# A change to a kernel

A Trainium2 kernel in raw Bass. Each change is traced through the code before it is run; then its result is given, and at the end why.

## The inputs

From the reference program:

~~~python
D_MODEL = 1024
BATCH = 1
SEQ = 512
DEPTH = 1
DEC_BATCH = 8
DEC_SEQ = 1
PAST_LEN = 4096
PAGE_SIZE = 128
W_SCONV = D_MODEL
K_SCONV = 3
W_CCONV = D_MODEL
K_CCONV = 31
D_IN_ALL = 3 * W_SCONV + 2 * W_CCONV + 2 * D_MODEL
N_EXPERTS = 64
TOP_K = 8
N_GROUPS = 8
TOPK_GROUPS = 4
D_EXPERT = D_MODEL // 4
D_SHARED = D_EXPERT
ROUTED_SCALE = 2.5
RMS_EPS = 1e-6
LN_EPS = 1e-5
kernel_name = "hybrid_gconv_conformer_moe_step"
_drawn_inputs = setup_inputs
def setup_inputs(seed: int = 0) -> dict:
    key = jax.random.key(seed)
    ks = list(jax.random.split(key, 40))
    nrm = lambda k, shape, s: jax.random.normal(k, shape, jnp.float32) * s
    L, D, E, F = DEPTH, D_MODEL, N_EXPERTS, D_EXPERT
    return {
        'x_prompt': nrm(ks[0], (BATCH, SEQ, D), 1.0),
        'x_sample': nrm(ks[1], (DEC_BATCH, DEC_SEQ, D), 1.0),
        'state_sconv': nrm(ks[2], (L, DEC_BATCH, K_SCONV - 1, W_SCONV), 1.0),
        'state_cconv': nrm(ks[3], (L, DEC_BATCH, K_CCONV - 1, W_CCONV), 0.5),
        'c_prompt': nrm(ks[4], (BATCH, D), 1.0),
        'c_sample': nrm(ks[5], (DEC_BATCH, D), 1.0),
        'w_ada': nrm(ks[6], (L, D, 6 * D), 0.5 * D ** -0.5),
        'b_ada': nrm(ks[7], (L, 6 * D), 0.02),
        'g_pre1': 1.0 + nrm(ks[8], (L, D), 0.02),
        'g_post1': 1.0 + nrm(ks[9], (L, D), 0.02),
        'g_pre2': 1.0 + nrm(ks[10], (L, D), 0.02),
        'g_post2': 1.0 + nrm(ks[11], (L, D), 0.02),
        'w_in': nrm(ks[12], (L, D, D_IN_ALL), D ** -0.5),
        'w_sconv': nrm(ks[13], (L, K_SCONV, W_SCONV), K_SCONV ** -0.5),
        'w_out_a': nrm(ks[14], (L, W_SCONV, D), W_SCONV ** -0.5),
        'w_cconv': nrm(ks[15], (L, K_CCONV, W_CCONV), K_CCONV ** -0.5),
        'b_cconv': nrm(ks[16], (L, W_CCONV), 0.02),
        'ln_g': 1.0 + nrm(ks[17], (L, W_CCONV), 0.02),
        'ln_b': nrm(ks[18], (L, W_CCONV), 0.02),
        'w_out_b': nrm(ks[19], (L, W_CCONV, D), W_CCONV ** -0.5),
        'b_out_b': nrm(ks[20], (L, D), 0.02),
        'w_o': nrm(ks[21], (L, D, D), D ** -0.5),
        'w_router': nrm(ks[22], (L, D, E), D ** -0.5),
        'e_bias': nrm(ks[23], (L, E), 0.01),
        'w1': nrm(ks[24], (L, E, D, F), D ** -0.5),
        'w3': nrm(ks[25], (L, E, D, F), D ** -0.5),
        'w2': nrm(ks[26], (L, E, F, D), F ** -0.5),
        'ws1': nrm(ks[27], (L, D, D_SHARED), D ** -0.5),
        'ws3': nrm(ks[28], (L, D, D_SHARED), D ** -0.5),
        'ws2': nrm(ks[29], (L, D_SHARED, D), D_SHARED ** -0.5),
    }
def setup_inputs(seed=0):
    import zlib
    import numpy as np
    out = dict(_drawn_inputs(seed))
    spreads = {}
    factors = {'g_post1': 3.122, 'g_post2': 8.0, 'ln_g': 5.758}
    for name, (base, spread) in spreads.items():
        noise = np.random.default_rng([zlib.crc32(name.encode()), seed]).standard_normal(out[name].shape)
        drawn = base * np.exp(spread * noise) if base else spread * noise
        out[name] = __import__('jax').numpy.asarray(drawn.astype(out[name].dtype))
    for name, factor in factors.items():
        out[name] = (out[name] * factor).astype(out[name].dtype)
    return out
~~~

## The kernel

This version passes the check below. Parts that the changes do not touch are left out, as marked.

~~~python
from contextlib import ExitStack
import concourse.bass as bass
from concourse import mybir
F32 = mybir.dt.float32
F32R = mybir.dt.float32r
F16 = mybir.dt.float16
I32 = mybir.dt.int32
U32 = mybir.dt.uint32
ALU = mybir.AluOpType
ACT = mybir.ActivationFunctionType
AX = mybir.AxisListType
ds = bass.ds
P = 128
# ... lines 14 to 23 left out
):
    D = x_prompt.shape[2]
    NP = x_prompt.shape[1]
# ... lines 27 to 29 left out
    C = D // P
    KS, KC = w_sconv.shape[1], w_cconv.shape[1]
    E, FE = w1.shape[1], w1.shape[3]
    TT = (T + P - 1) // P
    LAST = T - (TT - 1) * P
    TOPK, NG, TOPG = 8, 8, 4
    EG = E // NG
    NSEQ = NS + 1
    STRIP = P // 2
    STRIPS = (T * TOPK + E * (STRIP - 1)) // STRIP
    STEPS = (STRIPS + 3) // 4 * 2
    JOBS = STEPS + 2
    FT = FE // P
# ... lines 43 to 47 left out
    with ctx:
# ... lines 49 to 86 left out
        xT, hT, cv, va, mT = (region(n) for n in range(5))
# ... lines 88 to 107 left out
        RE = TT * E
# ... lines 109 to 112 left out
        eq, eqm = (xflat[:, o + n * TOPK * E:o + (n + 1) * TOPK * E].rearrange("p (k e) -> p k e", k=TOPK) for n in range(2))
# ... lines 114 to 118 left out
        sel, selm, repl = (xflat[:, o + n * RE:o + (n + 1) * RE].rearrange("p (i e) -> p i e", i=TT) for n in range(3))
# ... lines 120 to 133 left out
        ident = sb("ident", [P, P])
# ... lines 135 to 142 left out
        eactT = parts(("eactT", 256, F32))[0][:, :].rearrange("p (f s) -> p f s", f=2)
        vecs = sb("vecs", [P, NV])
        ada = sb("ada", [P, 6, C, NSEQ])
        sb("act_split_end", [P, 1024 - NV - 6 * C * NSEQ])
        ada4 = ada[:, :, :, :].rearrange("p a c s -> p (a c s)")[:, 2 * C * NSEQ:].rearrange("p (j n) -> p j n", j=C)
        stB = act5[:, 4 * R + 2 * D:4 * R + 2 * D + C * NS * (KC - 1)].rearrange("p (c n) -> p c n", c=C)
        assert 2 * D + C * NS * (KC - 1) <= R
        wide_n = [KC - 1 + NP, NS * KC, KS - 1 + NP, NS * KS, NS * KC]
# ... lines 151 to 160 left out
        rs = sb("rs", [P, T])
        tail = sb("tail", [P, C, 48])
        sflat = scr[:, :, :].rearrange("p n t -> p (n t)")
        one_of = act5[:, 2 * R + TT * D:2 * R + (2 * TT + 1) * D]
# ... lines 165 to 171 stand in the diff
        fold2 = tail[:, :, :].rearrange("p c n -> p (c n)")[:, 256:256 + E]
        w13 = [w6[:, a:a + 4096].rearrange("p (m n) -> p m n", m=2) for a in slot_at]
        w2raw = [w6[:, a + 4096:a + 6144].rearrange("p (k n) -> p k n", k=FT) for a in slot_at]
        ws13 = ring[:, 0, 0:4096].rearrange("p (m n) -> p m n", m=2)
        tailrows = rflat[0:48, ROWS0:ROWS0 + D]
        s1 = sb("s1", [P, C, NSEQ])
        smp = sb("smp", [P, C, NS])
        ebias = sb("ebias", [P, E])
        iot = sb("iot", [P, P])
        tokp1 = sb("tokp1", [P, TT])
# ... lines 182 to 185 left out
        mask16 = sb("mask16", [P, TT, E], F16)
        def s8(n):
            return sm[:, n, :].rearrange("p (i k) -> p i k", k=8)
        gates = sb("gates", [P, TT, TOPK])
        idxT = sb("idxT", [P, JOBS], I32)
        rowT = sb("rowT", [P, JOBS], I32)
        table = sb("table", [1, 5, E], I32)
        first_at, steps_of, used_by, half_of, few = (table[:, n, :] for n in range(5))
# ... lines 194 to 196 left out
        ps = ctx.enter_context(nc.psum_tensor("ps", [P, 8, 512], F32))
# ... lines 198 to 208 left out
        dve_step = sem("dve_step")
        pool_step = sem("pool_step")
        names = ("w_hi w_lo ada_row arow_done ada_T h_dve va_hi_act va_lo_pool h_lo_dve cv_lo_dve m_lo_dve sg_done ain_done acs_done abs_done glu_done ada2_done u_done v_done va_done "
                 "pa_chain pool_chain "
                 "vecs_pe vecs_act cT_pe cT_act xT_pe xT_act xs_pe xs_act xsq_act xstat_pe xrt_act stB_pe stB_act csilu_act "
                 "s1_dve xn_dve h_act h_s_dve tails_pe tailrows_act p2_dve g2_pe G2_act "
# ... lines 215 to 221 stand in the diff
        S = {n: sem(n) for n in names}
        rows_out = [sem(f"rows_out{b}") for b in range(2)]
        xg_in = sem("xg_in")
        y_out = [sem(f"y_out{b}") for b in range(2)]
# ... lines 226 to 229 left out
        def flat(ap):
            return ap.rearrange("p c t -> p (c t)")
# ... lines 232 to 234 left out
        def _(sp):
# ... lines 236 to 241 left out
            def passed():
                sp.sem_inc(S["passed"], 1)
            with sp.Fori(0, C // 2) as it:
                def ada_chunk(s):
                    chunk = sp.snap(it * 1024 + (s * 512 + 2 * D), min_val=2 * D, max_val=6 * D - 512)
# ... lines 247 to 250 left out
                for jj in range(2):
                    j = it * 2 + jj
                    for i, a in enumerate((4, 3, 0, 2, 1, 5, 6)):
# ... lines 254 to 256 left out
                        passed()
# ... lines 258 to 278 left out
                sp.dma_start(w2raw[slot],
                             w2[0, ds(e, 1), :, :].rearrange("a (k p) n -> p (a k) n", p=P)).then_inc(w2_in[slot], 16)
            for e in range(3):
# ... lines 282 to 287 stand in the diff
            sp.wait_ge(rows_out[0], 16 * 3)
            sp.wait_ge(rows_out[1], 16 * 2)
            up_weights(4, 5)
            down_weights(4, 5)
            sp.wait_ge(S["sh_mm"], 2 * FT)
# ... lines 293 to 295 left out
            def refill(e, before, u):
                slot = (u + 1) % DEEP
                steps = sp.value_load(used_by[0:1, ds(before, 1)], min_val=1, max_val=STEPS)
                sp.wait_ge(S["ex3"], steps)
                passed()
                up_weights(e, slot)
                sp.wait_ge(S["ex_y"], steps + 1)
                passed()
# ... lines 304 to 310 left out
            steps = sp.value_load(used_by[0:1, E - 4:E - 3], min_val=1, max_val=STEPS)
            sp.wait_ge(S["ex_y"], steps + 1)
            passed()
            sp.dma_start(x1back[:, 0:TT - 1, :], x1_dram[0:NP, :].rearrange("(i p) d -> p i d", p=P)).then_inc(spill, 16)
            sp.dma_start(x1back[0:LAST, TT - 1, :], x1_dram[NP:T, :]).then_inc(spill, 16)
            steps = sp.value_load(used_by[0:1, E - 3:E - 2], min_val=1, max_val=STEPS)
            sp.wait_ge(S["ex_y"], steps + 1)
# ... lines 318 to 348 left out
        def _(pool):
            n_step = [0]
            def link(ins):
                n_step[0] += 1
                ins.then_inc(pool_step, 1)
                pool.wait_ge(pool_step, n_step[0])
            for n in ("glu_done", "u_done", "va_done", "acs_done", "abs_done", "ain_done", "ada2_done", "v_done",
                      "m_done", "t_cp", "ex_yd", "ex_y"):
                pool.sem_inc(S[n], 1)
            pool.sem_inc(S["w_lo"], NU)
            pool.sem_inc(S["g_done"], 2)
            pool.sem_inc(S["m_chain"], 4)
            pool.sem_inc(S["yb_free"], 3)
# ... lines 362 to 389 left out
            pool.tensor_scalar(valid[:, :], tokp1[:, :], T + 0.5, None, ALU.is_lt).then_inc(consts, 1)
            pool.wait_ge(S["vecs_act"], 1)
            def split_lo(n, raw_slot, b):
                pool.wait_ge(S["w_hi"], n + 1)
                pool.tensor_tensor(wsplit[:, b, 1], raw[raw_slot], wsplit[:, b, 0], ALU.subtract).then_inc(S["w_lo"], 1)
# ... lines 395 to 398 left out
            def va_rest(c):
                pool.wait_ge(S["va_hi_act"], c + 1)
                pool.tensor_tensor(va_lo[:, c, :], va[:, c, :], va_hi[:, c, :], ALU.subtract).then_inc(S["va_lo_pool"], 1)
            split_lo(0, 0, 0)
            split_lo(1, 1, 1)
            with pool.Fori(0, C // 2) as it:
                for jj in range(2):
                    j = it * 2 + jj
                    for i in range(NU):
                        f = NU * jj + i
                        split_lo(it * 14 + (f + 2), (i + 2) % NU, f % 2)
                        if i == 3:
# ... lines 411 to 413 left out
                            pool.tensor_tensor(up[:, KS - 1:], acs[:, 0:NP], ain[:, 0:NP], ALU.mult).then_inc(S["pool_chain"], 1)
                            pool.tensor_tensor(us[:, :, KS - 1], acs[:, NP:T], ain[:, NP:T], ALU.mult).then_inc(S["pool_chain"], 1)
# ... lines 416 to 419 left out
                            pool.tensor_copy(tail[:, ds(j, 1), 38:40].rearrange("p a n -> p (a n)"), up[:, NP:NP + 2]).then_inc(S["pool_chain"], 1)
# ... lines 421 to 424 left out
                        if jj == 1 and i in (2, 3, 4, 6):
                            with pool.If(it > C // 2 - 2):
                                for c in {2: (0, 1), 3: (2, 3), 4: (4, 5), 6: (6, 7)}[i]:
                                    va_rest(c)
            for n in range(58, 80):
                split_lo(n, (n - 56) % 4, n % 2)
# ... lines 431 to 437 stand in the diff
            last_row, last_y = pool.alloc_register("last_row"), pool.alloc_register("last_y")
            pool.reg_mov(last_row, T - 1)
            pool.reg_mov(last_y, T * TOPK - 1)
            def wait_here():
                pool.sem_inc(S["passed"], 1)
            def gather(p, u):
                pool.tensor_copy(gidx[:, u:u + 1], idxT[:, ds(p, 1)]).then_inc(S["gcopy"], 1)
                pool.wait_ge(S["gcopy"], p + 1)
                wait_here()
                pool.indirect_dma_start(out=xg, out_offset=None, in_=h2_rows,
                                        in_offset=bass.IndirectOffsetOnAxis(ap=gidx[:, u:u + 1], axis=0),
                                        bounds_check=last_row, oob_is_err=False).then_inc(xg_in, 16)
            def scatter(p, u):
                pool.wait_ge(S["ex_yd"], p + 3)
                pool.tensor_copy(sidx[:, u:u + 1], rowT[:, ds(p, 1)]).then_inc(S["scopy"], 1)
                pool.wait_ge(S["scopy"], p + 1)
                wait_here()
                pool.indirect_dma_start(out=y_rows, out_offset=bass.IndirectOffsetOnAxis(ap=sidx[:, u:u + 1], axis=0),
                                        in_=yb[:, u, :], in_offset=None,
                                        bounds_check=last_y, oob_is_err=False).then_inc(y_out[u], 16)
            def rows_gone(u, gone):
                pool.wait_ge(y_out[u], gone)
                pool.sem_inc(S["yb_free"], 1)
            def step(it, u, gone, first=False):
                p = it * 2 + u
                pool.wait_ge(S["exT"], p * 2 + 2)
                gather(p + 1, 1 - u)
                if not first or it > 0:
                    scatter(p - 2, u)
                if not first or p > 2:
                    rows_gone(1 - u, gone + 16 * u)
            gather(0, 0)
            shared_gated(1)
            pool.wait_ge(S["table_dve"], 1)
            more = pool.value_load(few[0:1, 1:2], min_val=E // 4 - 2, max_val=STEPS // 2 - 2)
            for it in range(2):
                for u in range(2):
                    step(it, u, 0, True)
# ... lines 476 to 487 stand in the diff
            def mark(ins, name):
                ins.then_inc(S[name], 1)
            act.dma_start(c_tok[0:1, :], c_prompt).then_inc(crow_in, 16)
# ... lines 491 to 508 left out
            act.dma_start(ebias[:, :], e_bias.to_broadcast([P, E])).then_inc(late_in, 16)
            for c in range(C):
                act.wait_ge(S["xT_pe"], c + 1)
                mark(act.activation(xT[:, c, 0:NP], ps[:, c % 4, 0:NP], ACT.Copy), "xT_act")
# ... lines 513 to 530 left out
            def split_hi(raw_slot, b, loads):
                act.wait_ge(w_raw[raw_slot], loads)
                act.activation(wsplit[:, b, 0], raw[raw_slot], ACT.Copy).then_inc(S["w_hi"], 1)
# ... lines 534 to 545 left out
            def va_split(c):
                act.wait_ge(S["va_done"], c + 2)
                act.activation(va_hi[:, c, :], va[:, c, :], ACT.Copy).then_inc(S["va_hi_act"], 1)
# ... lines 549 to 552 left out
            def ada_rows(row, before):
                act.wait_ge(S["ada_row"], row)
                act.wait_ge(S["ada_T"], before)
                act.activation(arow[:, 0:512], ps[:, 4, :], ACT.Copy).then_inc(S["arow_done"], 1)
            with act.Fori(0, C // 2) as it:
                for jj in range(2):
                    j = it * 2 + jj
                    for i in range(NU):
                        f = NU * jj + i
                        bank = 2 * (f % 2)
# ... lines 563 to 601 left out
            def silu(j):
                act.wait_ge(S["ln_dve"], j + 1)
                for dst in (s_hi, cv):
                    ins = act.activation(dst[:, j, :], cv[:, j, :], ACT.Silu, bias=vecs[:, V_LB + j:V_LB + j + 1],
                                         scale=vecs[:, V_LG + j:V_LG + j + 1])
# ... lines 607 to 642 left out
            for j in range(C):
# ... lines 644 to 647 left out
                for h, (a, b) in enumerate(half):
                    ins = act.activation(tT[:, j, a:b], ps[:, q + h, 0:HT], ACT.Copy)
# ... lines 650 to 664 left out
            def x1_rows(i):
                n, b = (P if i < TT - 1 else LAST), (0, 2, 6, 0, 2)[i]
                act.wait_ge(S["x1t_T"], i + 1)
                act.activation(x1tok[0:n, i, :], ps[0:n, b:b + 2, :].rearrange("p b n -> p (b n)"), ACT.Copy).then_inc(S["x1t_done"], 1)
                act.wait_ge(S["x1t_done"], i + 1)
# ... lines 670 to 676 stand in the diff
            act.wait_ge(S["logits_pe"], 1)
            for h, (a, b) in enumerate(half):
                mark(act.activation(sg[:, a:b], ps[:, 4 + h, 0:HT], ACT.Copy), "lt_act")
            act.wait_ge(S["logits_pe"], 2)
# ... lines 681 to 683 left out
            preload(ACT.Silu)
            for i in range(3, TT):
                n = P if i < TT - 1 else LAST
                act.wait_ge(S["x1t_dve"], i - 2)
                act.dma_start(x1_dram[i * P:i * P + n, :], x1tok[0:n, i, :]).then_inc(spill, 16)
            def h2_rows_out(i):
# ... lines 690 to 693 left out
                act.activation(hx[0:n, i % 2, :], ps[0:n, 4:6, :].rearrange("p b n -> p (b n)"), ACT.Copy).then_inc(S["hx_done"], 1)
                act.wait_ge(S["hx_done"], i + 1)
                act.dma_start(h2_rows[i * P:i * P + n, :], hx[0:n, i % 2, :]).then_inc(rows_out[i % 2], 16)
            def shared_gate(f):
                act.wait_ge(S["sh_mm"], 2 * f + 1)
                if f == 1:
                    act.wait_ge(S["sh_act"], 1)
                for h, (a, b) in enumerate(half):
                    ins = act.activation(sg[:, a:b], ps[:, h, 0:HT], ACT.Silu)
                ins.then_inc(S["sh_ev"], 1)
            def shared_value(f):
                act.wait_ge(S["sh_mm"], 2 * f + 2)
                for h, (a, b) in enumerate(half):
                    ins = act.activation(rs[:, a:b], ps[:, 2 + h, 0:HT], ACT.Copy)
                ins.then_inc(S["sh_ev"], 1)
            h2_rows_out(0)
            h2_rows_out(1)
# ... lines 711 to 718 stand in the diff
                act.wait_ge(S["exT"], done)
                act.activation(flat(xe[:, 0:4, :]), ps[:, 0, :], ACT.Copy).then_inc(S["xe_act"], 1)
            def evict(p, u):
                act.wait_ge(S["ex_y"], p + 1)
                act.wait_ge(S["yb_free"], p + 1)
                act.activation(yb[:, 1 - u, :], ps[:, 4:6, :].rearrange("p b n -> p (b n)"), ACT.Copy).then_inc(S["ex_yd"], 1)
            first_rows(1)
# ... lines 726 to 741 stand in the diff
            mark(act.activation(G2, ps[:, 0:2, :].rearrange("p b n -> p (b n)"), ACT.Copy), "G2_act")
            mark(act.activation(G2s, ps[0:NS, 2:4, :].rearrange("p b n -> p (b n)"), ACT.Copy), "G2_act")
            def diagonals(n):
                if n >= 3:
                    act.wait_ge(S["stat_mm"], 3 * C + n - 1)
                for k in range(4):
                    ins = act.activation(diag[:, n % 2, k, :], ident[:, :], ACT.Copy, scale=gates[:, order[n], k:k + 1])
# ... lines 749 to 751 left out
            for n in range(TT):
# ... lines 753 to 759 left out
                act.activation(red[0:rows, 2:3], red[0:rows, 1:2], ACT.Sqrt, bias=eps[0:rows, 0:1], scale=1.0 / D).then_inc(S["fin_rt"], 1)
        @block.vector
        def _(dve):
            counts = {}
            def link(ins, name=None, wait=True):
                key = name or "dve_step"
                counts[key] = counts.get(key, 0) + 1
                ins.then_inc(S[name] if name else dve_step, 1)
                if wait:
                    dve.wait_ge(S[name] if name else dve_step, counts[key])
            tt, ts, stt = dve.tensor_tensor, dve.tensor_scalar, dve.scalar_tensor_tensor
            def bc(ap, n):
                return ap.unsqueeze(len(ap.shape)).to_broadcast(list(ap.shape) + [n])
            dve.wait_ge(S["xrt_act"], 2)
            link(dve.reciprocal(rs[:, :], rs[:, :]))
            for c in range(C):
                link(tt(hT[:, c, :], xT[:, c, :], rs[:, :], ALU.mult), "xn_dve", wait=False)
# ... lines 777 to 784 left out
            tt(h_hi[:, :, NP:T], smp[:, :, :], ada[:, 0, :, 1:NSEQ], ALU.add).then_inc(S["h_s_dve"], 1)
            tt(hT[:, :, NP:T], smp[:, :, :], ada[:, 0, :, 1:NSEQ], ALU.add).then_inc(S["h_s_dve"], 1)
            for c in range(C + 2):
                if c < C:
                    ts(hT[:, c, 0:NP], hT[:, c, 0:NP], s1[:, c, 0:1], ada[:, 0, c, 0:1], ALU.mult, ALU.add).then_inc(S["h_dve"], 1)
                if c == 2:
                    dve.wait_ge(S["h_s_dve"], 2)
                if c >= 2:
                    dve.wait_ge(S["h_act"], c - 1)
                    tt(h_lo[:, c - 2, :], hT[:, c - 2, :], h_hi[:, c - 2, :], ALU.subtract).then_inc(S["h_lo_dve"], 1)
# ... lines 795 to 797 left out
            with dve.Fori(0, C // 2) as it:
                for jj in range(2):
# ... lines 800 to 814 left out
                    tt(glus[:, :, KC - 1], ps[:, q + 1, NP - HT:HT], sg[:, NP:T], ALU.mult).then_inc(S["glu_done"], 1)
# ... lines 816 to 822 left out
                    for k in range(2, KC):
# ... lines 824 to 841 left out
                        elif k == 24:
                            dve.tensor_reduce(vv[:, NP:T], tmps[:, :, 0:KS], AX.X, ALU.add).then_inc(S["v_done"], 1)
# ... lines 844 to 854 left out
            tt(ada[:, 5], ada[:, 5], bc(vecs[:, V_POST2:V_POST2 + C], NSEQ), ALU.mult).then_inc(S["p2_dve"], 1)
# ... lines 856 to 860 left out
            def cv_rest(c):
                dve.wait_ge(S["s_act"], c + 1)
                tt(cv_lo[:, c, :], cv[:, c, :], s_hi[:, c, :], ALU.subtract).then_inc(S["cv_lo_dve"], 1)
# ... lines 864 to 871 left out
            for j in range(C):
                link(tt(cv[:, j, :], cv[:, j, :], rs[:, :], ALU.mult), "ln_dve", wait=False)
# ... lines 874 to 883 left out
            with dve.Fori(0, 2) as it:
                for jj in range(4):
# ... lines 886 to 896 left out
                    tt(m_lo[:, ds(j, 1), :].rearrange("p a t -> p (a t)"), mj, hj, ALU.subtract).then_inc(S["m_lo_dve"], 1)
            dve.wait_ge(S["tailrows_act"], 1)
            tt(fold2, ident[:, 0:E], ident[:, E:2 * E], ALU.add).then_inc(S["p2_dve"], 1)
            link(tt(ada[:, 2], ada[:, 2], bc(vecs[:, V_POST1:V_POST1 + C], NSEQ), ALU.mult))
            link(stt(out=s1[:, :, :], in0=ada[:, 4], scalar=1.0, in1=bc(vecs[:, V_PRE2:V_PRE2 + C], NSEQ),
# ... lines 902 to 904 left out
            link(tt(smp[:, :, :], tT[:, :, NP:T], ada[:, 2, :, 1:NSEQ], ALU.mult))
            link(tt(tT[:, :, NP:T], smp[:, :, :], rs[:, NP:T].unsqueeze(1).to_broadcast([P, C, NS]), ALU.mult))
            for c in range(C + 1):
                if c < C:
                    stt(out=tT[:, c, 0:NP], in0=tT[:, c, 0:NP], scalar=ada[:, 2, c, 0:1], in1=rs[:, 0:NP],
# ... lines 910 to 914 left out
            link(dve.reciprocal(rs[:, :], rs[:, :]))
            link(tt(smp[:, :, :], xT[:, :, NP:T], rs[:, NP:T].unsqueeze(1).to_broadcast([P, C, NS]), ALU.mult))
            link(tt(smp[:, :, :], smp[:, :, :], s1[:, :, 1:NSEQ], ALU.mult))
# ... lines 918 to 928 stand in the diff
            strip_i = e64[:, 5, :].bitcast(I32)
            first_strip = red[:, 0:1]
            link(dve.memset(one64, 1.0))
            dve.wait_ge(S["score_s_act"], 2)
            dve.wait_ge(late_in, 32)
            link(tt(sel, score, ebias[:, :].unsqueeze(1).to_broadcast([P, TT, E]), ALU.add))
            gs, g8, gi, gm, gneg, t8, wk8, wsum, wk9, val8 = (s8(n) for n in range(10))
# ... lines 936 to 938 left out
            top = eq
            for i in range(TT):
                for q in range(NG):
                    link(dve.max(out=top[:, q, 8 * i:8 * i + 8], in_=sel[:, i, q * EG:(q + 1) * EG]),
                         wait=(i == TT - 1 and q == NG - 1))
            tops = top[:, :, 0:8 * TT].rearrange("p q (i r) -> p i q r", r=8)
            link(tt(gs, tops[:, :, :, 0], tops[:, :, :, 1], ALU.add))
            for i in range(TT):
                link(dve.max(out=g8[:, i, :], in_=gs[:, i, :]), wait=(i == TT - 1))
            link(dve.memset(g8[:, :, TOPG:8], -2 * NEG))
            for i in range(TT):
                link(dve.match_replace(out=gm[:, i, :], in_to_replace=g8[:, i, :], in_values=gs[:, i, :], imm_value=2 * NEG),
                     wait=(i == TT - 1))
            link(ts(gneg, gm, 1.5 * NEG, NEG, ALU.is_gt, ALU.mult))
            link(tt(selm.rearrange("p i (g q) -> p (i g) q", g=NG), sel.rearrange("p i (g q) -> p (i g) q", g=NG),
                    bc(gneg.rearrange("p i g -> p (i g)"), EG), ALU.add))
            for i in range(TT):
                link(dve.max(out=t8[:, i, :], in_=selm[:, i, :]), wait=(i == TT - 1))
            for i in range(TT):
                link(dve.match_replace(out=repl[:, i, :], in_to_replace=t8[:, i, :], in_values=selm[:, i, :], imm_value=2 * NEG),
                     wait=(i == TT - 1))
            link(stt(out=mask16[:, :, :], in0=repl, scalar=1.5 * NEG, in1=bc(valid[:, :], E), op0=ALU.is_le, op1=ALU.mult), "mask_dve")
            def each(ap):
                return ap.unsqueeze(1).to_broadcast([P, TT, E])
# ... lines 963 to 965 left out
            link(ts(strip_i, cnt_ps, STRIP - 1.0, None, ALU.add))
            link(ts(strip_i, strip_i, 6, None, ALU.logical_shift_right))
            link(ts(strips, strip_i, 1.0, float(STRIP), ALU.max, ALU.mult))
            link(dve.tensor_tensor_scan(out=incl, data0=one64, data1=strips, initial=0.0, op0=ALU.mult, op1=ALU.add))
            link(stt(out=base1, in0=incl, scalar=1.0, in1=strips, op0=ALU.add, op1=ALU.subtract))
            link(tt(tmpr, rank_ps, each(base1), ALU.add))
            link(tt(place_of, tmpr, mask16[:, :, :], ALU.mult))
            for i in range(TT):
                link(dve.max(out=val8[:, i, :], in_=place_of[:, i, :]), wait=(i == TT - 1))
            link(ts(place, val8, -1.0, None, ALU.add))
            link(ts(row_i, place, P - 1, None, ALU.bitwise_and))
            link(dve.tensor_copy(g8, row_i))
# ... lines 978 to 1005 stand in the diff
            turn_of, beyond = strip_i[0:1, :], below[0:1, :]
            first = ps[0:1, 6, 3 * P:4 * P].rearrange("a (p two) -> a p two", two=2)[:, :, 0]
            link(ts(turn_of, first, 1.0, 43.0, ALU.add, ALU.mult))
            link(ts(turn_of, turn_of, 8, None, ALU.logical_shift_right))
            link(stt(out=beyond, in0=turn_of, scalar=-float(DEEP), in1=first, op0=ALU.mult, op1=ALU.add))
            link(ts(one64[0:1, :], beyond, RING - 1.5, 2.0 * R, ALU.is_gt, ALU.mult))
            link(ts(beyond, beyond, 1.0, float(SLOT), ALU.add, ALU.mult))
# ... lines 1013 to 1015 left out
            def token_tile(i, u):
                n = [(0, 3)[u]]
                eight = wsum[:, 1, :]
                def chain(ins, wait=True):
                    n[0] += 1
                    ins.then_inc(S["late_chain"], 1)
                    if wait:
# ... lines 1023 to 1025 left out
                def of_all(ap):
                    return at(ap).unsqueeze(1).to_broadcast([P, TOPK, E])
                if u > 0:
                    dve.wait_ge(S["late_chain"], i * LA + n[0])
                if u == 0:
                    chain(tt(eq, of_all(place_of), bc(at(val8), E), ALU.is_equal))
                    chain(tt(eqm, eq, of_all(score), ALU.mult))
                    chain(dve.tensor_reduce(eight, eqm, AX.X, ALU.add), wait=False)
                else:
                    chain(dve.tensor_reduce(wsum[:, 0, 0:1], eight, AX.X, ALU.add))
                    chain(dve.reciprocal(wsum[:, 0, 1:2], wsum[:, 0, 0:1]))
                    chain(tt(eight, eight, wsum[:, 0, 1:2].to_broadcast([P, TOPK]), ALU.mult))
                    chain(ts(at(gates), eight, ROUTED_SCALE, None, ALU.mult), wait=False)
            def second_rows(done):
                dve.wait_ge(S["exT"], done)
# ... lines 1041 to 1046 stand in the diff
                    with dve.If(it < TT):
                        tile = dve.snap(tile_no, min_val=0, max_val=TT - 1)
# ... lines 1049 to 1058 stand in the diff
                acc = accb[n % 2][0:rows, :]
                if n >= 2:
                    dve.wait_ge(rows_out[n % 2], 16 * (n // 2 + 3 - n % 2))
                if n == 0:
                    dve.wait_ge(smp_in, 48)
                    link(ts(acc, ysmp[0], gates[0:rows, i, 0:1], None, ALU.mult))
                    for k in range(1, TOPK):
                        link(stt(out=acc, in0=ysmp[k], scalar=gates[0:rows, i, k:k + 1], in1=acc, op0=ALU.mult, op1=ALU.add))
                else:
                    b, loads = 2 * ((n - 1) % 2) + 1, 16 * ((n - 1) // 2 + 1)
                    dve.wait_ge(yk_in[b][0], loads)
                    link(ts(acc, yk[b][:, 0, :], gates[:, i, 4:5], None, ALU.mult))
                    for k in range(5, TOPK):
                        if k == 6:
                            dve.wait_ge(yk_in[b][1], loads)
                        link(stt(out=acc, in0=yk[b][:, k - 4, :], scalar=gates[:, i, k:k + 1], in1=acc, op0=ALU.mult, op1=ALU.add))
# ... lines 1075 to 1085 left out
        def _(pe):
            def mark(ins, name):
                ins.then_inc(S[name], 1)
            mm, tr = pe.matmul, pe.transpose
# ... lines 1090 to 1233 left out
            for i in range(TT):
                n = P if i < TT - 1 else LAST
                b = (0, 2, 6, 0, 2)[i]
                if i >= 3:
                    pe.wait_ge(S["x1t_done"], i - 2)
                elif i == 2:
                    pe.wait_ge(S["lrt_act"], 4)
                for c in range(C):
                    ins = tr(ps[0:n, b + c // 4, (c % 4) * P:(c % 4 + 1) * P], xT[:, c, i * P:i * P + n], ident[:, :])
                ins.then_inc(S["x1t_T"], 1)
# ... lines 1244 to 1250 stand in the diff
            mark(ins, "logits_pe")
            pe.wait_ge(S["lt_act"], 2)
            pe.wait_ge(S["x1t_done"], 3)
            pe.wait_ge(S["p2_dve"], 2)
            for i in range(TT):
                n = P if i < TT - 1 else LAST
                ins = mm(ps[0:n, 6, i * E:(i + 1) * E], sg[:, i * P:i * P + n], fold2, start=True, stop=True)
            mark(ins, "logits_pe")
            def h2_T(i):
# ... lines 1260 to 1262 left out
                for c in range(C):
                    ins = tr(ps[0:n, 4 + c // 4, (c % 4) * P:(c % 4 + 1) * P], hT[:, c, i * P:i * P + n], ident[:, :])
                ins.then_inc(S["hx_T"], 1)
            def shared_up(f, m, h):
                w = ws13[:, m].rearrange("p (k n) -> p k n", k=C)[:, :, f * P:(f + 1) * P]
                a, b = half[h]
                for k in range(C):
                    ins = mm(ps[:, 2 * m + h, 0:HT], w[:, k, :], hT[:, k, a:b], start=(k == 0), stop=(k == C - 1))
                if h == 1:
                    ins.then_inc(S["sh_mm"], 1)
            h2_T(0)
            pe.wait_ge(w_late, 16 * C + 32)
            pe.wait_ge(S["x1t_done"], 3)
            pe.wait_ge(S["x1t_dve"], TT - 3)
# ... lines 1277 to 1280 left out
            for i in range(TT):
                for q in range(i):
                    mm(ps[:, 6, i * E:(i + 1) * E], ones16[:, :], mask16[:, q, :], start=(q == 0), stop=False)
                mm(ps[:, 6, i * E:(i + 1) * E], upper[:, :], mask16[:, i, :], start=(i == 0), stop=True)
            for i in range(TT):
                ins = mm(ps[:, 6, RE:RE + E], ones16[:, :], mask16[:, i, :], start=(i == 0), stop=(i == TT - 1))
# ... lines 1287 to 1291 left out
            h2_T(4)
            pe.wait_ge(S["sh_ev"], 1)
            shared_up(1, 0, 0)
# ... lines 1295 to 1300 stand in the diff
            ins.then_inc(S["idx_mm"], 1)
            pe.wait_ge(S["es_dve"], 1)
            mm(ps[0:1, 6, 3 * P:4 * P], red[:, 0:1], ident[:, :], start=True, stop=True).then_inc(S["es_pe"], 1)
            pe.wait_ge(S["sh_ev"], 2)
            shared_up(1, 1, 0)
            shared_up(1, 1, 1)
            pe.wait_ge(S["sh_ev"], 3)
            def rows_T(h):
                v = xg.rearrange("s (m c) -> s c m", c=C)
                for c in range(4 * h, 4 * h + 4):
                    ins = tr(ps[:, h, (c % 4) * P:(c % 4 + 1) * P], v[:, c, :], ident[:, :])
                return ins
            def up_product(bank, w):
                for k in range(C):
                    for a in range(2):
# ... lines 1316 to 1331 stand in the diff
            rows_T(1).then_inc(S["exT"], 1)
            pe.wait_ge(S["sh_ev"], 4)
            pe.wait_ge(S["table_dve"], 1)
            at_step = pe.alloc_register("step_pe")
            pe.reg_mov(at_step, 0)
            def expert(e, u, turn):
                slot = (u + 1) % DEEP
                steps = pe.value_load(steps_of[0:1, ds(e, 1)], min_val=0, max_val=STEPS)
                pe.wait_ge(w_big[slot], turn * 32 + (48 if slot < RING else 32))
                pe.wait_ge(w2_in[slot], turn * 16 + 16)
                with pe.If(steps > 0):
                    with pe.Fori(0, steps) as n:
                        p = pe.snap(at_step, min_val=0, max_val=STEPS - 1)
                        at_slot = pe.value_load(first_at[0:1, ds(p, 1)], min_val=0, max_val=slot_at[DEEP - 1])
                        up = [[t.rearrange("p (k n) -> p k n", k=C)
                               for t in (w6[:, ds(at_slot + m * 2048, 2048)], w13[slot][:, m])] for m in range(2)]
                        down = [w6[:, ds(at_slot + 4096, 2048)].rearrange("p (k n) -> p k n", k=FT), w2raw[slot]]
                        pe.wait_ge(S["xe_act"], p + 1)
                        pe.wait_ge(S["xe_dve"], p + 1)
                        up_product(2, up[0]).then_inc(S["ex1"], 1)
# ... lines 1352 to 1370 stand in the diff
                f = (4, 6, 0, 2, 4)[n]
                for h in range(2):
                    for k in range(FT):
# ... lines 1374 to 1384 stand in the diff
            for h in range(2):
                ins = mm(ps[0:NS, 2 + h, :], ident[0:NSEQ, 1:NSEQ], grow[:, h * 512:(h + 1) * 512], start=True, stop=True)
            mark(ins, "g2_pe")
# ... lines 1388 to 1390 left out
            for n in range(1, TT):
# ... lines 1392 to 1396 left out
                for k in range(4):
                    if k % 2 == 0:
                        pe.wait_ge(yk_in[b][k // 2], loads)
                    for h in range(2):
                        ins = mm(ps[:, f + h, :], diag[:, n % 2, k, :], yk[b][:, k, h * 512:(h + 1) * 512],
# ... lines 1402 to 1424 left out
~~~

## The check

Each version is built for the chip and then run in the instruction-level simulator with its race detector on. The run must end, and the outputs must be finite and agree with the reference within bounds. A version can fail by a data race, a semaphore race, a deadlock, NaN or inf, wrong values, a read of memory that it has not written, or a refusal by the build. The simulator fills memory that was never written with NaN and refuses most reads of bytes that still belong to an earlier tile.

## Change 1, to the kernel above

~~~diff
--- before.py
+++ after.py
@@ -165,7 +165,7 @@
         NA, NB = TOPK * P // 2, TOPK * JOBS
         oneA = one_of[:, 0:TT * NA].bitcast(F16).rearrange("p (i k n) -> p i k n", i=TT, k=TOPK)
         oneB = one_of[:, TT * NA:TT * (NA + NB)].bitcast(F16).rearrange("p (i k a n) -> p i k a n", i=TT, k=TOPK, a=2)
-        oneE = eqm.rearrange("p k e -> p (k e)")[:, 0:NB // 2].bitcast(F16).rearrange("p (k n) -> p k n", k=TOPK)
+        oneEs = [t.rearrange("p k e -> p (k e)")[:, 0:NB // 2].bitcast(F16).rearrange("p (k n) -> p k n", k=TOPK) for t in (eq, eqm)]
         assert TT * (NA + NB) <= TT * D + 160
         xg = sflat[:, 0:D]
         esil, eact = sg[:, 0:256], rs[:, 0:256]
@@ -215,7 +215,7 @@
                  "mean_pe cen_dve lrt_act ln_dve s_act x1_dve x1n_dve h2_act h2_s_dve logits_pe "
                  "lt_act score0_dve score_s_act mask_dve rank_pe idx_dve table_dve late_chain t_dve "
                  "g_done m_done m_chain t_cp stat_mm sqd idx_ab idx_mm hx_T hx_done "
-                 "x1t_T x1t_done x1t_dve sh_mm sh_ev sh_act "
+                 "x1t_T x1t_done x1t_dve h2_dve oneE_dve token_act turn_pool sh_mm sh_ev sh_act "
                  "exT xe_act xe_dve ex1 ex3 ex_sil ex_mul exA ea_act "
                  "ex_y ex_yd gcopy scopy passed yb_free es_dve es_pe y_there "
                  "diag_act yacc fin_sq fin_rt fin_out").split()
@@ -282,6 +282,7 @@
                 up_weights(e, e + 1)
                 down_weights(e, e + 1)
             sp.wait_ge(S["idx_mm"], 1)
+            sp.wait_ge(xg_in, 16)
             sp.wait_ge(spill, 16 * TT)
             up_weights(3, 4)
             down_weights(3, 4)
@@ -431,7 +432,15 @@
             def shared_gated(f):
                 pool.wait_ge(S["sh_ev"], 2 * f + 2)
                 pool.tensor_tensor(scr[:, 2 + f, :], sg[:, :], rs[:, :], ALU.mult).then_inc(S["sh_act"], 1)
+            def turn(i):
+                pool.wait_ge(S["oneE_dve"], i + 1)
+                pool.tensor_tensor(oneB[:, i, :, 1, :], oneEs[i % 2], iot[:, 0:TOPK].unsqueeze(2).to_broadcast([P, TOPK, JOBS]), ALU.mult
+                                   ).then_inc(S["turn_pool"], 1)
+            for i in range(3):
+                turn(i)
             shared_gated(0)
+            for i in range(3, TT):
+                turn(i)
             pool.wait_ge(rows_out[0], 16 * 3)
             pool.wait_ge(rows_out[1], 16 * 2)
             pool.wait_ge(S["idx_dve"], 1)
@@ -476,12 +485,25 @@
             with pool.Fori(0, more) as it:
                 for u in range(2):
                     step(it + 2, u, it * 16 + 16)
-            scatter(more * 2 + 2, 0)
-            rows_gone(1, more * 16 + 16)
-            scatter(more * 2 + 3, 1)
-            for b in range(2):
-                pool.wait_ge(y_out[b], more * 16 + 32)
+            odd = pool.value_load(few[0:1, 3:4], min_val=0, max_val=1)
+            with pool.If(odd > 0):
+                p = more * 2 + 4
+                pool.wait_ge(S["exT"], p * 2 + 2)
+                scatter(p - 2, 0)
+                rows_gone(1, more * 16 + 16)
+                scatter(p - 1, 1)
+                rows_gone(0, more * 16 + 32)
+                scatter(p, 0)
+                pool.wait_ge(y_out[0], more * 16 + 48)
                 wait_here()
+            with pool.If(odd < 1):
+                scatter(more * 2 + 2, 0)
+                rows_gone(1, more * 16 + 16)
+                scatter(more * 2 + 3, 1)
+                pool.wait_ge(y_out[0], more * 16 + 32)
+                wait_here()
+            pool.wait_ge(y_out[1], more * 16 + 32)
+            wait_here()
             pool.sem_inc(S["y_there"], 1)
         @block.scalar
         def _(act):
@@ -670,7 +692,7 @@
                 act.dma_start(x1_dram[i * P:i * P + n, :], x1tok[0:n, i, :]).then_inc(spill, 16)
             for i in range(3):
                 x1_rows(i)
-            for c in range(C):
+            for c in range(C - 2):
                 act.wait_ge(S["x1n_dve"], c + 1)
                 mark(act.activation(hT[:, c, 0:NP], hT[:, c, 0:NP], ACT.Identity, bias=ada[:, 3, c, 0:1],
                                     scale=s1[:, c, 0:1]), "h2_act")
@@ -711,8 +733,15 @@
             shared_gate(0)
             h2_rows_out(2)
             h2_rows_out(3)
+            def token(i):
+                act.wait_ge(S["oneE_dve"], i + 1)
+                act.activation(oneB[:, i, :, 0, :], oneEs[i % 2], ACT.Copy, scale=tokp1[:, i:i + 1]).then_inc(S["token_act"], 1)
+            token(0)
             shared_value(0)
+            token(1)
             h2_rows_out(4)
+            for i in range(2, TT):
+                token(i)
             shared_gate(1)
             shared_value(1)
             def first_rows(done):
@@ -726,16 +755,25 @@
             act.wait_ge(S["sh_act"], 2)
             act.wait_ge(S["table_dve"], 1)
             pairs = act.value_load(few[0:1, 0:1], min_val=E // 4, max_val=STEPS // 2)
+            odd = act.value_load(few[0:1, 3:4], min_val=0, max_val=1)
+            def one_pass(p, u):
+                evict(p, u)
+                act.wait_ge(S["ex1"], p + 1)
+                act.activation(esil, ps[:, 2, 0:256], ACT.Silu).then_inc(S["ex_sil"], 1)
+                for f in range(FT):
+                    act.wait_ge(S["exA"], p * 2 + (f + 1))
+                    act.activation(eactT[:, f, :], ps[:, 6 + f, 0:P], ACT.Copy).then_inc(S["ea_act"], 1)
+                first_rows(p * 2 + 3)
             with act.Fori(0, pairs) as it:
                 for u in range(2):
-                    p = it * 2 + u
-                    evict(p, u)
-                    act.wait_ge(S["ex1"], p + 1)
-                    act.activation(esil, ps[:, 2, 0:256], ACT.Silu).then_inc(S["ex_sil"], 1)
-                    act.wait_ge(S["exA"], p + 1)
-                    act.activation(flat(eactT), ps[:, 6, 0:256], ACT.Copy).then_inc(S["ea_act"], 1)
-                    first_rows(p * 2 + 3)
-            evict(pairs * 2, 0)
+                    one_pass(it * 2 + u, u)
+            with act.If(odd > 0):
+                one_pass(pairs * 2, 0)
+                evict(pairs * 2 + 1, 1)
+                act.sem_inc(S["passed"], 1)
+            with act.If(odd < 1):
+                evict(pairs * 2, 0)
+                act.sem_inc(S["passed"], 1)
             preload(ACT.Sqrt)
             act.wait_ge(S["late_chain"], LA * TT)
             act.wait_ge(S["g2_pe"], 1)
@@ -918,11 +956,13 @@
             link(tt(hT[:, :, NP:T], smp[:, :, :], ada[:, 3, :, 1:NSEQ], ALU.add), "h2_s_dve")
             for c in range(C):
                 link(tt(hT[:, c, 0:NP], xT[:, c, 0:NP], rs[:, 0:NP], ALU.mult), "x1n_dve", wait=False)
+            dve.wait_ge(S["x1n_dve"], C)
+            for c in range(C - 2, C):
+                ts(hT[:, c, 0:NP], hT[:, c, 0:NP], s1[:, c, 0:1], ada[:, 3, c, 0:1], ALU.mult, ALU.add).then_inc(S["h2_dve"], 1)
             for i in range(3, TT):
                 n, b = (P if i < TT - 1 else LAST), (0, 2, 6, 0, 2)[i]
                 dve.wait_ge(S["x1t_T"], i + 1)
                 dve.tensor_copy(x1tok[0:n, i, :], ps[0:n, b:b + 2, :].rearrange("p b n -> p (b n)")).then_inc(S["x1t_dve"], 1)
-            dve.wait_ge(S["x1n_dve"], C)
             dve.wait_ge(S["x1t_T"], TT)
             link(dve.memset(score[:, TT - 1, :], 0.5), "score0_dve")
             strips, incl, base1, one64, below = (e64[:, n, :] for n in range(5))
@@ -978,28 +1018,30 @@
             link(ts(row_i, place, 7, None, ALU.logical_shift_right))
             link(dve.tensor_copy(gi, row_i))
             for i in range(TT):
-                link(tt(oneE, iot[:, 0:JOBS].unsqueeze(1).to_broadcast([P, TOPK, JOBS]), bc(gi[:, i, :], JOBS), ALU.is_equal))
-                ts(oneB[:, i, :, 0, :], oneE, tokp1[:, i:i + 1], None, ALU.mult)
-                link(tt(oneB[:, i, :, 1, :], oneE, bc(iot[:, 0:TOPK], JOBS), ALU.mult), wait=False)
+                if i >= 2:
+                    dve.wait_ge(S["token_act"], i - 1)
+                    dve.wait_ge(S["turn_pool"], i - 1)
+                tt(oneEs[i % 2], iot[:, 0:JOBS].unsqueeze(1).to_broadcast([P, TOPK, JOBS]), bc(gi[:, i, :], JOBS), ALU.is_equal).then_inc(S["oneE_dve"], 1)
                 tt(oneA[:, i], iot[:, :].unsqueeze(1).to_broadcast([P, TOPK, P]), bc(g8[:, i, :], P), ALU.is_equal).then_inc(S["idx_ab"], 1)
-                dve.wait_ge(dve_step, counts["dve_step"])
             link(ts(below, incl, 1.0 / STRIP, slotid[:, 0:1], ALU.mult, ALU.is_le))
             link(dve.tensor_reduce(first_strip, below, AX.X, ALU.add))
             link(ts(first_strip, first_strip, E - 1.0, None, ALU.min), "es_dve")
             dve.wait_ge(S["idx_mm"], 1)
             link(ts(idxT[:, :], ps[:, 7, 0:JOBS], -1.0, None, ALU.add), "idx_dve")
-            unused = eq.rearrange("p k e -> p (k e)")[:, 0:JOBS]
+            unused = repl[:, 0, 0:JOBS] if JOBS <= E else sel.rearrange("p i e -> p (i e)")[:, 0:JOBS]
             link(ts(unused, ps[:, 7, 0:JOBS], 0.5, 1e6, ALU.is_lt, ALU.mult), wait=False)
             link(ts(half_of, incl[0:1, :], 1.0 / STRIP, None, ALU.mult), wait=False)
             link(ts(used_by, incl[0:1, :], 1.0 / STRIP, 1.0, ALU.mult, ALU.add), wait=False)
-            link(ts(few, incl[0:1, E - 1:E].to_broadcast([1, E]), 1.0 / STRIP, 3.0, ALU.mult, ALU.add))
+            link(ts(few, incl[0:1, E - 1:E].to_broadcast([1, E]), 1.0 / STRIP, 1.0, ALU.mult, ALU.add))
             link(ts(half_of, half_of, 1, None, ALU.logical_shift_right), wait=False)
             link(ts(used_by, used_by, 1, None, ALU.logical_shift_right), wait=False)
-            link(ts(few, few, 2, None, ALU.logical_shift_right))
+            link(ts(few, few, 1, None, ALU.logical_shift_right))
+            link(ts(few[:, 0:2], few[:, 0:2], 1, None, ALU.logical_shift_right))
+            link(ts(few[:, 3:4], few[:, 3:4], 1, None, ALU.bitwise_and), wait=False)
             link(ts(few[:, 1:2], few[:, 1:2], -2.0, None, ALU.add), wait=False)
             link(dve.tensor_copy(steps_of[:, 0:1], half_of[:, 0:1]), wait=False)
             link(tt(steps_of[:, 1:E - 1], half_of[:, 1:E - 1], half_of[:, 0:E - 2], ALU.subtract), wait=False)
-            link(stt(out=steps_of[:, E - 1:E], in0=few[:, 0:1], scalar=2.0, in1=half_of[:, E - 2:E - 1], op0=ALU.mult, op1=ALU.subtract), wait=False)
+            link(tt(steps_of[:, E - 1:E], few[:, 2:3], half_of[:, E - 2:E - 1], ALU.subtract), wait=False)
             link(stt(out=unused, in0=ps[:, 7, 0:JOBS], scalar=float(TOPK), in1=unused, op0=ALU.mult, op1=ALU.add))
             link(stt(out=rowT[:, :], in0=ps[:, 7, JOBS:2 * JOBS], scalar=-float(TOPK), in1=unused, op0=ALU.add, op1=ALU.add), wait=False)
             dve.wait_ge(S["es_pe"], 1)
@@ -1041,6 +1083,14 @@
                 dve.tensor_copy(flat(xe[:, 4:8, :]), ps[:, 1, :]).then_inc(S["xe_dve"], 1)
             second_rows(2)
             pairs = dve.value_load(few[0:1, 0:1], min_val=E // 4, max_val=STEPS // 2)
+            odd = dve.value_load(few[0:1, 3:4], min_val=0, max_val=1)
+            def one_pass(p):
+                dve.wait_ge(S["ex_sil"], p + 1)
+                dve.wait_ge(S["ex3"], p + 1)
+                for f in range(FT):
+                    cols = slice(f * P, (f + 1) * P)
+                    tt(eact[:, cols], esil[:, cols], ps[:, 3, cols], ALU.mult).then_inc(S["ex_mul"], 1)
+                second_rows(p * 2 + 4)
             with dve.Fori(0, pairs) as it:
                 for u in range(2):
                     p = it * 2 + u
@@ -1049,10 +1099,10 @@
                         token_tile(tile, u)
                         if u:
                             dve.reg_add(tile_no, tile_no, 1)
-                    dve.wait_ge(S["ex_sil"], p + 1)
-                    dve.wait_ge(S["ex3"], p + 1)
-                    tt(eact, esil, ps[:, 3, 0:256], ALU.mult).then_inc(S["ex_mul"], 1)
-                    second_rows(p * 2 + 4)
+                    one_pass(p)
+            with dve.If(odd > 0):
+                one_pass(pairs * 2)
+                dve.sem_inc(S["passed"], 1)
             for n in range(TT):
                 i = order[n]
                 rows = P if i < TT - 1 else LAST
@@ -1244,7 +1294,10 @@
             pe.wait_ge(S["h2_s_dve"], 1)
             pe.wait_ge(late_in, 32)
             for k in range(C):
-                pe.wait_ge(S["h2_act"], k + 1)
+                if k < C - 2:
+                    pe.wait_ge(S["h2_act"], k + 1)
+                else:
+                    pe.wait_ge(S["h2_dve"], k - (C - 3))
                 for h, (a, b) in enumerate(half):
                     at = k % 2 * E
                     ins = mm(ps[at:at + E, 4 + h, 0:HT], wr[:, k, :], hT[:, k, a:b], start=(k < 2), stop=(k >= C - 2))
@@ -1295,6 +1348,8 @@
             shared_up(1, 0, 1)
             for i in range(TT):
                 pe.wait_ge(S["idx_ab"], i + 1)
+                pe.wait_ge(S["token_act"], i + 1)
+                pe.wait_ge(S["turn_pool"], i + 1)
                 for k in range(TOPK):
                     ins = mm(ps[:, 7, 0:2 * JOBS], oneA[:, i, k, :], oneB[:, i, k, :, :].rearrange("p a n -> p (a n)"), start=(i == 0 and k == 0),
                              stop=(i == TT - 1 and k == TOPK - 1))
@@ -1316,16 +1371,13 @@
                         ins = mm(ps[a * STRIP:(a + 1) * STRIP, bank, 0:FE], xe[:, k, a * STRIP:(a + 1) * STRIP], w[a][:, k, :],
                                  start=(k == 0), stop=(k == C - 1))
                 return ins
-            def act_T(src, bank):
-                for f in range(FT):
-                    ins = tr(ps[:, bank, f * P:(f + 1) * P], src[:, f * P:(f + 1) * P], ident[:, :])
-                return ins
-            def down_products(w):
+            def act_T(f):
+                return tr(ps[:, 6 + f, 0:P], eact[:, f * P:(f + 1) * P], ident[:, :])
+            def down_products(w, k):
                 for h in range(2):
-                    for k in range(FT):
-                        for a in range(2):
-                            ins = mm(ps[a * STRIP:(a + 1) * STRIP, 4 + h, :], eactT[:, k, a * STRIP:(a + 1) * STRIP],
-                                     w[a][:, k, h * 512:(h + 1) * 512], start=(k == 0), stop=(k == FT - 1))
+                    for a in range(2):
+                        ins = mm(ps[a * STRIP:(a + 1) * STRIP, 4 + h, :], eactT[:, k, a * STRIP:(a + 1) * STRIP],
+                                 w[a][:, k, h * 512:(h + 1) * 512], start=(k == 0), stop=(k == FT - 1))
                 return ins
             pe.wait_ge(xg_in, 16)
             rows_T(0).then_inc(S["exT"], 1)
@@ -1352,19 +1404,22 @@
                         up_product(3, up[1]).then_inc(S["ex3"], 1)
                         pe.wait_ge(xg_in, p * 16 + 32)
                         rows_T(0).then_inc(S["exT"], 1)
-                        pe.wait_ge(S["ex_mul"], p + 1)
-                        act_T(eact, 6).then_inc(S["exA"], 1)
+                        for f in range(FT):
+                            pe.wait_ge(S["ex_mul"], p * 2 + (f + 1))
+                            act_T(f).then_inc(S["exA"], 1)
                         rows_T(1).then_inc(S["exT"], 1)
-                        pe.wait_ge(S["ea_act"], p + 1)
                         pe.wait_ge(S["ex_yd"], p + 2)
-                        down_products(down).then_inc(S["ex_y"], 1)
+                        pe.wait_ge(S["ea_act"], p * 2 + 1)
+                        down_products(down, 0)
+                        pe.wait_ge(S["ea_act"], p * 2 + 2)
+                        down_products(down, 1).then_inc(S["ex_y"], 1)
                         pe.reg_add(at_step, at_step, 1)
             with pe.Fori(0, E // DEEP) as g:
                 for u in range(DEEP):
                     expert(g * DEEP + u, u, g)
             for u in range(E % DEEP):
                 expert(E // DEEP * DEEP + u, u, E // DEEP)
-            pairs = pe.value_load(few[0:1, 0:1], min_val=E // 4, max_val=STEPS // 2)
+            passes = pe.value_load(few[0:1, 2:3], min_val=E // 2, max_val=STEPS)
             def shared_down(n):
                 i = order[n]
                 rows = P if i < TT - 1 else LAST
@@ -1374,11 +1429,11 @@
                         ins = mm(ps[0:rows, f + h, :], scr[:, 2 + k, i * P:i * P + rows], ws2_back[:, k, h * 512:(h + 1) * 512],
                                  start=(k == 0), stop=(n == 0 and k == FT - 1))
                 return ins
-            pe.wait_ge(S["xe_act"], pairs * 2 + 1)
-            pe.wait_ge(S["xe_dve"], pairs * 2 + 1)
+            pe.wait_ge(S["xe_act"], passes + 1)
+            pe.wait_ge(S["xe_dve"], passes + 1)
             pe.wait_ge(w_late, 16 * C + 48)
             shared_down(1)
-            pe.wait_ge(S["ex_yd"], pairs * 2 + 2)
+            pe.wait_ge(S["ex_yd"], passes + 2)
             mark(shared_down(0), "stat_mm")
             for h in range(2):
                 mm(ps[:, h, :], firstrow[:, :], grow[:, h * 512:(h + 1) * 512], start=True, stop=True)
~~~

### Trace

1. Hunks in order.
- oneE becomes oneEs, F16 views of eq and eqm.
- New semaphores: h2_dve, oneE_dve, token_act, turn_pool.
- SP waits xg_in 16 before up_weights(3, 4).
- Pool writes the turn half of oneB. Its tail splits into odd and even branches.
- ACT does 6 of the 8 h2 chunks and DVE the last 2. ACT writes the token half of oneB.
- ACT's pass becomes one_pass, with eactT filled per f from banks 6 and 7, plus an odd branch.
- DVE drops the oneB products, moves `unused`, and rebuilds few as pairs, more, passes, odd. ex_mul counts twice per pass.
- PE follows h2_dve, token_act and turn_pool, transposes per f, splits the down products by k, and ends on passes.

2. Constants: T = 520, TT = 5, STRIPS = (4160 + 4032) // 64 = 128, STEPS = 131 // 4 * 2 = 64, JOBS = 66. oneEs needs NB // 2 = 264 fp32 words of eq's 512, so it fits. JOBS exceeds E, so `unused` is the first 66 words of sel. Sel's last printed use is the routing, before the one-hot loop on the same engine, with linked waits between.

3. One-hot pipeline. DVE i=0 and i=1 write eq and eqm without a wait. For i=2 it waits token_act 1 and turn_pool 1, so both readers of eq are done. For i=4 it waits 3 and 3, the readers of trip 2. Does eq still hold `top`? Its last read, the gs sum, was linked. PE waits idx_ab, token_act and turn_pool i+1 before reading oneA and oneB. Both oneB halves have a writer: ACT for 0, Pool for 1.

4. Can the interleaving block? Pool does turn(0..2), then shared_gated(0) waits sh_ev 2, which follows ACT's token(0) and shared_value(0). Token(0) needs only oneE_dve 1. Turn(2) needs oneE 3, hence token_act 1 and turn_pool 1. ACT's token(1) needs oneE 2. h2_rows_out(4) depends on h2_T(4), which PE issues before its sh_ev 1 wait. Token(3) needs oneE 4, hence token_act 2 and turn_pool 2; token(4) needs turn_pool 3, all within turn(0..2). No cycle.
ACT Copy with a [P,1] scale is the form that `diagonals` also uses, and the Trainium skill's ScalarE page on activation gives scale as a per-partition pointer.

5. h2 split. DVE waits x1n_dve 8, then rewrites chunks 6 and 7 with h2_dve 1 and 2. PE for k=6 waits h2_dve 6-5 = 1, for k=7 waits 2. ACT increments h2_act six times, and PE asks at most 6. Whether a left-out line asks 8 cannot be seen.

6. SP's new wait: the first gather needs rows_out from ACT, idx_dve, and its own index copy; none printed needs weights of slot 4. The second gather follows exT 2, after PE saw xg_in 16, so the increment is unambiguous.

7. Table arithmetic. few = (strips + 1) >> 1 = passes, linked. Columns 0 and 1 shift again to passes // 2 = pairs. Column 3 takes & 1. Column 1 loses 2. steps_of of the last expert is few[2] minus half_of, so the PE loops total exactly `passes`. At least 64 strips give passes >= 32 and pairs >= 16, matching the bounds.

8. PE pass. act_T(f) writes bank 6+f; bank 7's earlier DVE readers precede table_dve in DVE's queue. ACT copies after exA 2p+1 and 2p+2. Down products with k=0 set start in banks 4 and 5 on halves 0-63 and 64-127, which are different quadrants, and k=1 accumulates. No other start falls between in a quadrant. The next pass's eactT write waits for an act_T issued after these products. Matmuls complete in order, so this is ordered.

9. Eviction counts in the odd case, with more = m, pairs = m+2, extra pass p = 2m+4. yb_free gets 3 at start, 2m+1 in steps p=3..2m+3, and two from the odd branch: 2m+6. ACT's last evict(2m+5) waits 2m+6. This closes. Scatters 2m+2, 2m+3 and 2m+4 are issued, and y_out[0] ends at 16(m+3) = 16m+48, as waited.

10. Does the gather count match too? Pool issues gather(0, 0), then step p issues gather(p+1, 1-u). The first two trips cover p=0..3, the Fori covers p=4..2m+3. Gathers 0..2m+4 make 2m+5 in all, so xg_in reaches 16(2m+5).
PE in each pass has `pe.wait_ge(xg_in, p * 16 + 32)` before rows_T(0). For the even case the last pass is p=2m+3 and asks 16(2m+5): met exactly. For the odd case the last pass is p=2m+4 and asks 16(2m+6).
The odd branch of Pool reads wait exT, scatter(p-2), rows_gone, scatter(p-1), rows_gone, scatter(p). It has no gather. Nothing printed else increments xg_in.

11. Follow-through. With odd = 1, PE stops at xg_in. It never transposes eact, so exA does not reach 2p+1, and ACT's one_pass stops there. ex_y stays short, and Pool's scatter(p-1), which waits ex_yd p+2, stops as well: evict(p) gives ex_yd p+1 counting the initial one, and p+2 needs evict(p+1), which needs that missing ex_y. Pool's exT wait at p*2+2 is met by the previous pass, so Pool does not revive anything. It is a full stop.
In `step` that same exT wait guards the refill of xg, yet here no refill follows it.

12. Is odd reached? strips is the sum over 64 experts of max(1, ceil(count/64)), with 4160 assignments at a mean of 65. Roughly half the experts take two strips, so passes is somewhere near 48 and its parity depends on the drawn data. It cannot be computed here.

13. Weighing: data ordering, banks and table values close on the printed lines. The single fault is the missing sixteen counts on xg_in in the odd branch: certain to hang if passes is odd, harmless if even. With the inputs unseen, a hang is the likelier forecast, and the even parity is the route to a pass.

Verdict before the run: it deadlocks (chance of passing: 24 in 100).

### Result

The version deadlocked.

~~~text
DeadlockException: Deadlock detected!
simulate(): machine quiescent with 15 timeline(s) still parked — deadlock:
  The program has branches, so an instruction said to be still to come may never run.
  Core 0: PE is stuck at I-8306 (Matmult, kernel.py:1366): xg_in (Sem240) is 784 and must be >= 800. Everything found on this core that adds to it has run; PL I-1060 (DMACopy, kernel.py:456) is the last in program order.
  Core 0: DVE is stuck at I-3524 (TensorCopy, kernel.py:1083): exT (Sem215) is 98 and must be >= 100. PE I-8309 (Matmult, kernel.py:1366) adds 1 on each pass of its loop, and PE is stuck in that loop at I-8306; 1 more instruction would add to it.
  Core 0: SP is stuck at I-588 (DMACopy, kernel.py:324): y_there (Sem232) is 0 and must be >= 1. PL I-1199 (EventSemaphore) would add 1, but comes 27 instructions after I-8533, where PL is s
~~~

## Trying a fix

Step 10 found this fault. PE's xg_in wait for 800 puts p at 48, so passes is 49; Pool issued 49 gathers, hence 784. DVE's exT and SP's y_there waits follow. The odd branch must issue gather(p + 1, 1) after its exT wait; the other engines' odd counts already match.

~~~diff
--- before.py
+++ after.py
@@ -490,4 +490,5 @@
                 p = more * 2 + 4
                 pool.wait_ge(S["exT"], p * 2 + 2)
+                gather(p + 1, 1)
                 scatter(p - 2, 0)
                 rows_gone(1, more * 16 + 16)
~~~

The extra gather brings xg_in to 800 and gcopy to 50, exactly what PE and Pool ask. Waiting exT 98 first means xg has been transposed before it is refilled. Column 49 of idxT exists, and the largest bounded index, 65, fits in 66 columns. Scatter, ex_yd and yb_free counts close for 49 passes. The remaining risk is a race in the reworked one-hot or tail code, or on left-out lines, that the hang hid. Chance of passing: 84 in 100.

The patched version passed the check.

The run confirms that the added gather ends the hang and that no further fault showed with these inputs. It does not exercise an even pass total, and the patched version was not run on a chip. The patch cures the fault: the fiftieth step of 16 comes from gather(49, 1), issued behind the branch's existing exT wait. That gather reads index column 49, one past the last pass: the rows of pass 48 came with the forty-ninth gather, and in every pass PE waits for the gather after its own. The patch takes back no part of the change.

## Why change 1 failed

A wait for at least a count passes only once the semaphore has reached that count.

Before the change every engine ran whole pairs of passes. Pool's `more` was pairs less two, so it issued 2·pairs + 1 gathers, and the last pair's second pass asked PE for exactly that many times 16. Each step fetched the rows of its successor, so an added pass needs one more fetch than that.

A chip run with an odd pass total would also hang, since the wait can never be met; not run there.

The trace in hindsight. Step 10 decided it, and its count holds.

Step 11 is false in one place: "Pool's scatter(p-1), which waits ex_yd p+2, stops as well: evict(p) gives ex_yd p+1 counting the initial one". One initial count plus evict(0) to evict(p) make p + 2, so scatter(p - 1) is satisfied. By the counts, Pool halts at scatter(p), which waits p + 3 and needs evict(p + 1). The hang follows all the same.

Step 12 could only leave the parity open; the run settled it as odd. Step 5 left the unseen h2_act waits open; the patched version keeps that split and passes.

To carry over. When a loop's total gains an odd tail outside the paired loop, count every increment that the extra pass waits for, on every producing queue, including the prefetch for a successor that the extra pass itself waits for, even when no successor runs.
